# A change to a kernel

A Trainium2 kernel in raw Bass. Each change is traced through the code before it is run; then its result is given, and at the end why.

## The inputs

From the reference program:

~~~python
D_MODEL = 1024
BATCH = 1
SEQ = 256
DEPTH = 2
CHUNK = 64
N_A = DEPTH // 2
N_B = DEPTH - N_A
RET_HEADS = 4
RET_DK = D_MODEL // RET_HEADS
RET_DV = 2 * RET_DK
RET_V = RET_HEADS * RET_DV
MLA_HEADS = 8
QK_NOPE = 128
QK_ROPE = 64
V_HEAD = 128
Q_LORA = 256
KV_LORA = 128
Q_BLOCK = 128
N_EXPERTS = 16
N_GROUPS = 4
EXPERTS_PER_GROUP = N_EXPERTS // N_GROUPS
TOP_K = 2
D_EXPERT = 512
ROPE_THETA = 10000.0
EPS = 1e-6
kernel_name = "yoco_retention_mla_grouped_moe"
_drawn_inputs = setup_inputs
def setup_inputs(seed: int = 0) -> dict:
    key = jax.random.key(seed)
    ks = jax.random.split(key, 32)
    f32 = jnp.float32
    D = D_MODEL
    def nrm(k, shape, fan_in, mult=1.0):
        return jax.random.normal(k, shape, f32) * (mult * fan_in ** -0.5)
    def gain(k, shape):
        return 1.0 + 0.02 * jax.random.normal(k, shape, f32)
    offset = jax.random.randint(ks[2], (BATCH, 1), 0, 4096, dtype=jnp.int32)
    positions = offset + jnp.arange(SEQ, dtype=jnp.int32)[None, :]
    return {
        "x": jax.random.normal(ks[0], (BATCH, SEQ, D), f32),
        "c": jax.random.normal(ks[1], (BATCH, D), f32),
        "positions": positions,
        "w_mod": nrm(ks[3], (DEPTH, D, 6 * D), D, 0.5),
        "b_mod": 0.02 * jax.random.normal(ks[4], (DEPTH, 6 * D), f32),
        "norm_mix": gain(ks[5], (DEPTH, D)),
        "norm_ffn": gain(ks[6], (DEPTH, D)),
        "ret_w_in": nrm(ks[7], (N_A, D, 2 * D + 2 * RET_V), D),
        "ret_w_out": nrm(ks[8], (N_A, RET_V, D), RET_V),
        "w_mod_kv": nrm(ks[9], (D, 2 * D), D, 0.5),
        "b_mod_kv": 0.02 * jax.random.normal(ks[10], (2 * D,), f32),
        "norm_kv": gain(ks[11], (D,)),
        "mla_w_kv_a": nrm(ks[12], (D, KV_LORA + QK_ROPE), D),
        "mla_kv_norm": gain(ks[13], (KV_LORA,)),
        "mla_w_kv_b": nrm(ks[14], (KV_LORA, MLA_HEADS * (QK_NOPE + V_HEAD)), KV_LORA),
        "mla_w_q_a": nrm(ks[15], (N_B, D, Q_LORA), D),
        "mla_q_norm": gain(ks[16], (N_B, Q_LORA)),
        "mla_w_q_b": nrm(ks[17], (N_B, Q_LORA, MLA_HEADS * (QK_NOPE + QK_ROPE)), Q_LORA),
        "mla_w_o": nrm(ks[18], (N_B, MLA_HEADS * V_HEAD, D), MLA_HEADS * V_HEAD),
        "router_w": nrm(ks[19], (D, N_EXPERTS), D),
        "router_b": 0.01 * jax.random.normal(ks[20], (N_EXPERTS,), f32),
        "moe_w_gate": nrm(ks[21], (DEPTH, N_EXPERTS, D, D_EXPERT), D),
        "moe_w_up": nrm(ks[22], (DEPTH, N_EXPERTS, D, D_EXPERT), D),
        "moe_w_down": nrm(ks[23], (DEPTH, N_EXPERTS, D_EXPERT, D), D_EXPERT),
        "final_norm": gain(ks[24], (D,)),
    }
def setup_inputs(seed=0):
    import zlib
    import numpy as np
    out = dict(_drawn_inputs(seed))
    spreads = {}
    factors = {'b_mod_kv': 4.69,
     'norm_kv': 8.0,
     'mla_kv_norm': 8.0,
     'mla_q_norm': 8.0,
     'final_norm': 2.86}
    for name, (base, spread) in spreads.items():
        noise = np.random.default_rng([zlib.crc32(name.encode()), seed]).standard_normal(out[name].shape)
        drawn = base * np.exp(spread * noise) if base else spread * noise
        out[name] = __import__('jax').numpy.asarray(drawn.astype(out[name].dtype))
    for name, factor in factors.items():
        out[name] = (out[name] * factor).astype(out[name].dtype)
    return out
~~~

## The kernel

This version passes the check below. Parts that the changes do not touch are left out, as marked.

~~~python
from contextlib import ExitStack
import numpy as np
import concourse.bass as bass
from concourse import mybir
F32 = mybir.dt.float32
I32 = mybir.dt.int32
ALU = mybir.AluOpType
ACT = mybir.ActivationFunctionType
AX = mybir.AxisListType
P = 128
D = 1024
KT = D // P
# ... lines 13 to 16 left out
MH, NOPE, ROPE, VH = 8, 128, 64, 128
HALF = ROPE // 2
QL, KVL = 256, 128
NE, NG, EG = 16, 4, 4
DE = 512
PAIRS = NE // 2
SLOTS = 64
ROUNDS = SEQ // SLOTS
CH = 64
SOFT = float(NOPE + ROPE) ** -0.5
RING = 6
C_IDENT = 0
C_TRI = C_IDENT + P
C_ONES = C_TRI + P
# ... lines 31 to 33 left out
C_ROW = C_SUM4 + NE
# ... lines 35 to 40 left out
C_ALL = C_DECAY + RH * SEQ
# ... lines 42 to 64 left out
MODV = [(0, 0), (0, 1), (0, 2), (0, 3), (0, 4), (0, 5), (2, 0), (2, 1)] + [(1, i) for i in range(6)]
FIRST_MOD = 4
# ... lines 67 to 74 stand in the diff
        FOLDED[(_v, _half)] = len(FOLDED) + 1
MOD_STORED = {}
for _v, _w in enumerate(MODV):
# ... lines 78 to 89 stand in the diff
    ROUND_MODS.append(list(range(_m, _m + MODS_PER_ROUND[_r])))
    _m += len(ROUND_MODS[-1])
    if _r >= EARLY:
        STREAM.append(("win", _r))
    if _r > EARLY:
# ... lines 95 to 111 stand in the diff
            return ctx.enter_context(nc.sbuf_tensor(name, shape, dt))
        def sem(name):
            return ctx.enter_context(nc.semaphore(name))
# ... lines 115 to 119 left out
        gate = sb("gate", [P, 4, D])
        part = sb("part", [P, 2, D])
        cst = sb("cst", [P, C_ALL])
        rows, late = acc[0:N_ROWS, 0, :], acc[0:N_LATE, 1, :]
        gains = sb("gains", [3, P])
        cols = sb("cols", [P, KT, N_ROWS])
        cols_n = sb("cols_n", [P, KT, N_ROWS])
        gcol = sb("gcol", [P, KT, N_LATE])
        gcol_n = sb("gcol_n", [P, KT, N_LATE])
        ffn_n = sb("ffn_n", [P, 2, 2, KT])
        ffn_scale = sb("ffn_scale", [P, KT])
        wrm = sb("wrm", [P, KT, 32])
        shifted = sb("shifted", [P, NE])
        fixed = sb("fixed", [P, NE])
        logit = sb("logit", [P, TT, NE])
        eps = sb("eps", [P, 1])
        lat_gain = sb("lat_gain", [P, 3])
# ... lines 137 to 142 stand in the diff
        msq, var, root, rstd = stat[:, 0:4], stat[:, 4:8], stat[:, 8:12], stat[:, 12:16]
# ... lines 144 to 147 left out
        cmp1 = sb("cmp1", [P, TT * NG * EG * EG])
# ... lines 149 to 159 left out
        row_id = sb("row_id", [P, 1], I32)
# ... lines 161 to 169 left out
        at = [0]
# ... lines 171 to 184 left out
        prod = take(1024).rearrange("p (f s) -> p f s", f=2)
        at[0] = spare
# ... lines 187 to 193 stand in the diff
        def yT(k):
# ... lines 195 to 198 left out
        at[0] = kept
# ... lines 200 to 209 left out
        at[0] = kept
        hnT = take(2048).rearrange("p (k s) -> p k s", s=SEQ)
        oT = hnT
# ... lines 213 to 227 left out
        bank = [ctx.enter_context(nc.psum_tensor(f"bank{i}", [P, 512], F32)) for i in range(8)]
        mla_bank = bank[4:] + bank[:4]
        att_bank = [mla_bank[7], mla_bank[0], mla_bank[5]]
        ident = cst[:, C_IDENT:C_IDENT + P]
        tri = cst[:, C_TRI:C_TRI + P]
        ones = cst[:, C_ONES:C_ONES + P]
        slots0 = cst[:, C_SLOT:C_SLOT + SLOTS]
        outs = [nc.dram_tensor(f"outs{l}", (2 * SEQ, D), F32, kind="Internal").ap() for l in range(2)]
        def tok(tt):
            return slice(tt * P, (tt + 1) * P)
# ... lines 238 to 241 left out
        landed = [[sem(f"landed{f}_{i}") for i in range(RING)] for f in range(2)]
# ... lines 243 to 245 left out
        x_in = [sem(f"x_in{i}") for i in range(TT)]
        small_in, pos_in, cst_in, decay_in, gb_in, fn_in, router_in = (
            sem(n) for n in ("small_in", "pos_in", "cst_in", "decay_in", "gb_in", "fn_in", "router_in"))
        raw_dve, raw_act = sem("raw_dve"), sem("raw_act")
        rows_turned, cols_copied, c_silu = (sem(n) for n in ("rows_turned", "cols_copied", "c_silu"))
        angles_ready, trig_ready = sem("angles_ready"), sem("trig_ready")
# ... lines 252 to 259 stand in the diff
            sem(n) for n in ("win_done", "rope_mult", "rope_done", "v_copied", "g_silu"))
        ret_scores, inner_ready, o_done, o_var, o_root, o_norm, yh_ready, yh_turned, yT_copied = (
            sem(n) for n in ("ret_scores", "inner_ready", "o_done", "o_var", "o_root", "o_norm",
                             "yh_ready", "yh_turned", "yT_copied"))
        mix_done, h_prod, h_ready = sem("mix_done"), sem("h_prod"), sem("h_ready")
        h_turned, ht_act, ht_dve, prep_ready, fixed_done, fixed_copied = (
# ... lines 266 to 277 left out
        kv_done, kv_act, kv_dve, qb_done, qb_act, qb_dve, kr_mult, kr_ready, qr_mult, qr_ready = (
            sem(n) for n in ("kv_done", "kv_act", "kv_dve", "qb_done", "qb_act", "qb_dve", "kr_mult",
                             "kr_ready", "qr_mult", "qr_ready"))
# ... lines 281 to 287 left out
        S = {n: sem(n) for n in MOE}
# ... lines 289 to 293 left out
            def step(self, eng, ins):
                self.n += 1
                ins.then_inc(self.s, 1)
                eng.wait_ge(self.s, self.n)
        block = ctx.enter_context(nc.Block())
        @block.sync
        def _(sp):
            def source(kind, n):
                if kind == "mod":
                    m, b = MODV[n // 2]
                    w = t["w_mod_kv"] if m == 2 else t["w_mod"][m]
                    if n < FIRST_MOD:
                        c = (1 - n % 2) * D + (n // 2) * 512
                        return w[:, c:c + 512].rearrange("(p k) n -> p k n", p=P)
                    return w[:, b * D:(b + 1) * D].rearrange("(p k) n -> p k n", p=P)[:, 4 * (n % 2):4 * (n % 2) + 4, :]
                if kind == "win":
                    b = WIN[n]
                    return t["ret_w_in"][0, :, b * 512:(b + 1) * 512].rearrange("(k p) n -> p k n", p=P)
                if kind == "wout":
                    return t["ret_w_out"][0, n * 512:(n + 1) * 512, :].rearrange("(p k) n -> p k n", p=P)
                if kind == "kva":
                    return t["mla_w_kv_a"].rearrange("(p k) n -> p k n", p=P)
                if kind == "qa":
                    return t["mla_w_q_a"][0].rearrange("(p k) n -> p k n", p=P)
                if kind == "kvb":
                    return t["mla_w_kv_b"].rearrange("(k p) n -> p k n", p=P)
                if kind == "qb":
                    return t["mla_w_q_b"][0].rearrange("(k p) n -> p k n", p=P)
                n = int(kind[2])
                return t["mla_w_o"][0, n * 512:(n + 1) * 512, :].rearrange("(k p) n -> p k n", p=P)
            def load(i, src, halves=(0, 1)):
                if len(src.shape) == 4:
                    dst = slot(i).rearrange("p (a k n) -> p a k n", a=2, k=2)
                    for f in halves:
                        sp.dma_start(dst[:, f], src[:, f]).then_inc(landed[f][i % RING], 16)
                    return
                k, n = src.shape[1], src.shape[2]
                dst = slot(i)[:, 0:k * n].rearrange("p (k n) -> p k n", k=k)
                for f in halves:
                    ks, ns = slice(0, k), slice(f * n // 2, (f + 1) * n // 2)
                    if k > 1:
                        ks, ns = slice(f * k // 2, (f + 1) * k // 2), slice(0, n)
                    sp.dma_start(dst[:, ks, ns], src[:, ks, ns]).then_inc(landed[f][i % RING], 16)
            def matrix(l, pair, j):
                w = t[("moe_w_gate", "moe_w_up", "moe_w_down")[j // 2]][l]
                w = w[bass.ds(pair * 2 + j % 2, 1)]
                if j < 4:
# ... lines 341 to 347 stand in the diff
                if (kind, n) == ("wout", 3):
                    s, v = mix_done, 4
                sp.wait_ge(s, v)
# ... lines 351 to 370 left out
            for l in range(2):
# ... lines 372 to 400 left out
                def freed(j, begun):
                    if j == 0:
                        sp.wait_ge(S["gate_done"], begun)
                    if j == 2:
                        sp.wait_ge(S["up_done"], begun * 2)
                    if j == 4:
                        sp.wait_ge(S["down_done"], begun * 2)
# ... lines 408 to 438 left out
                for f in range(2):
                    for j in range(4, 6):
                        load(base + 14 + j, matrix(l, 3, j), (f,))
                with sp.Fori(4, PAIRS) as pair:
                    begun = sp.value_load(bounds[l][0:1, bass.ds(pair, 1)], min_val=1, max_val=ROUNDS * PAIRS * (l + 1))
# ... lines 444 to 452 stand in the diff
            sp.wait_ge(stored, 16 * TT)
        @block.tensor
        def _(pe):
# ... lines 456 to 459 left out
            def keep_warm(n, b):
                for _ in range(n):
                    pe.matmul(bank[b][:], ones, cst[:, 0:512], start=True, stop=True)
# ... lines 463 to 494 left out
            def mod_fold(m):
                pe.wait_ge(mod_sum, m + 1)
                v, f = divmod(m, 2)
                for j in range(4):
# ... lines 499 to 524 stand in the diff
                for k in range(KT):
# ... lines 526 to 572 left out
            for r in range(EARLY, 12):
# ... lines 574 to 598 left out
                if r >= 4 and r % 2 == 0:
# ... lines 600 to 609 left out
                                        start=(f == 0), stop=(f == 1))
# ... lines 611 to 616 stand in the diff
                    pe.wait_ge(g_silu, 2 * hd + 2)
# ... lines 618 to 623 left out
            def wout(i, tt):
# ... lines 625 to 638 left out
            pe.wait_ge(o_norm, 8)
# ... lines 640 to 667 stand in the diff
                n = 1 + 2 * l
                def turn_h(tt, f):
                    for j in range(4):
                        k = 4 * f + j
                        at = bank[(5, 6, 7, 4)[2 * tt + f]][:, j * P:(j + 1) * P]
                        if tt == 1 and f == 1 and j >= 2:
                            at = bank[6][:, (j - 2) * P:(j - 1) * P]
# ... lines 675 to 700 left out
                for tt in range(TT):
# ... lines 702 to 708 stand in the diff
                ins.then_inc(counted, 1)
                pe.matmul(bank[4][:, 0:TT * NE], tri, chosen[:].rearrange("p t e -> p (t e)"), start=True, stop=False)
                pe.matmul(bank[4][:, NE:2 * NE], ones, chosen[:, 0, :], start=False, stop=True).then_inc(ranked, 1)
                keep_warm(1, 5)
# ... lines 713 to 718 stand in the diff
                    chosen_slots = pick_last if last else pick
                    with pe.Fori(begin, end) as u:
                        pe.wait_ge(S["picked"], u + pair + (PAIRS - 1) * l + (0 if last else 1))
# ... lines 722 to 840 left out
            def item(name, k):
# ... lines 842 to 844 left out
            kva = item("kva", 0)[:, 0:KT * 192].rearrange("p (k n) -> p k n", k=KT)
            pe.wait_ge(xn_dve, 8)
            pe.wait_ge(xn_act, 8)
            for tt in range(TT):
                for k in range(KT):
# ... lines 850 to 856 stand in the diff
                    ins = pe.matmul(mla_bank[5][:, f * SEQ:(f + 1) * SEQ], kr_w[:, f, k, :], hnT[:, k, :],
                                    start=(k == 0), stop=(k == KT - 1))
            ins.then_inc(kr_raw, 1)
            qa = item("qa", 0)[:, 0:KT * QL].rearrange("p (k n) -> p k n", k=KT)
            pe.wait_ge(xn_dve, 12)
            pe.wait_ge(xn_act, 12)
            for tt in range(TT):
                for k in range(KT):
# ... lines 865 to 872 stand in the diff
            pe.wait_ge(lat_norm, 4)
            for j in range(2):
                for tt in range(TT):
                    ins = pe.transpose(mla_bank[0][:, (2 * j + tt) * P:(2 * j + tt + 1) * P], qn[:, tt, j * P:(j + 1) * P], ident)
            ins.then_inc(lat_turned, 1)
# ... lines 878 to 883 stand in the diff
            pe.wait_ge(kr_mult, 2)
# ... lines 885 to 890 left out
            qb = item("qb", 0)[:, 0:2 * 1536].rearrange("p (k h n) -> p k h n", k=2, h=MH)
# ... lines 892 to 931 left out
            def attend(hd):
# ... lines 933 to 937 left out
# ... lines 938 to 943 stand in the diff
# ... lines 944 to 955 left out
            for i in range(2):
                w = item(f"wo{i}", 0).rearrange("p (k n) -> p k n", k=4)
# ... lines 958 to 970 stand in the diff
            A = act.activation
            act.dma_start(cst[:, 0:C_DECAY], t["constants"][:, 0:C_DECAY]).then_inc(cst_in, 16)
            act.dma_start(rows[13:15, :], t["norm_mix"]).then_inc(small_in, 16)
            act.dma_start(posi, t["positions"].to_broadcast([P, SEQ])).then_inc(pos_in, 16)
# ... lines 975 to 999 left out
            def modulate(n, dst, which, shift):
                for b in (1, 3):
                    act.wait_ge(y_turned, 2 * n + b + 1)
                    for f in range(2):
                        k = 2 * b + f
                        A(dst[:, k, :], bank[4 + b][:, f * SEQ:(f + 1) * SEQ], ACT.Identity,
                          bias=modc[:, shift + k:shift + k + 1],
# ... lines 1007 to 1009 left out
            A(cpad[:, :, 0], cols[:, :, 0], ACT.Silu).then_inc(c_silu, 1)
            squares_of(0)
            def copy_head(hd, g):
                act.wait_ge(yh_turned, 2 * hd + g + 1)
# ... lines 1014 to 1019 stand in the diff
# ... lines 1020 to 1032 left out
            for r in range(12):
# ... lines 1034 to 1050 left out
                    copy_head(hd - 1, 1)
# ... lines 1052 to 1061 stand in the diff
                    act.wait_ge(rt_sq, 3 * l + sq)
                    A(root[:, tt:tt + 1], msq[:, sq - 1:sq], ACT.Sqrt, bias=bias, scale=1.0 / D).then_inc(rt_root, 1)
                def copy_turned(b, q):
                    act.wait_ge(h_turned, 4 * l + q + 1)
                    A(xnT[:, 4 * (q % 2):4 * (q % 2) + 4, tok(q // 2)], bank[b][:].rearrange("p (k s) -> p k s", k=4), ACT.Copy).then_inc(ht_act, 1)
# ... lines 1067 to 1075 stand in the diff
                copy_turned(6, 1)
                act.wait_ge(h_ready, 4 * l + 4)
                A(y[:, 1, 512:1024], h[:, 1, 512:1024], ACT.Square, accum_out=msq[:, 2:3]).then_inc(rt_sq, 1)
# ... lines 1079 to 1113 left out
            act.dma_start(gate[:, 0, :], t["final_norm"].unsqueeze(0).to_broadcast([P, D])).then_inc(fn_in, 16)
# ... lines 1115 to 1122 stand in the diff
            for tt in range(TT):
                act.wait_ge(qa_raw, 1)
                A(qn[:, tt, :], mla_bank[6][:, tt * QL:(tt + 1) * QL], ACT.Square, accum_out=msq[:, 2 + tt:3 + tt]).then_inc(lat_sq, 1)
            act.wait_ge(lat_ms, 2)
            A(root[:, 0:4], var[:, 0:4], ACT.Sqrt).then_inc(lat_root, 1)
# ... lines 1128 to 1152 left out
            def head_out(hd):
                act.wait_ge(att_o, hd + 1)
                A(oT[:, hd, :], mla_bank[3 + hd % 2][:, 0:SEQ], ACT.Copy).then_inc(oT_ready, 1)
            head_exp(0)
            for hd in range(MH):
                if hd + 1 < MH:
                    head_exp(hd + 1)
                head_turned(hd)
# ... lines 1161 to 1166 stand in the diff
        def _(dve):
# ... lines 1168 to 1204 left out
            def scales(which, scol, gain):
                scale_steps.step(dve, dve.scalar_tensor_tensor(scale[:, which, :], modc[:, scol:scol + 8], 1.0,
                                                               gain, ALU.add, ALU.mult))
# ... lines 1208 to 1245 left out
            dve.wait_ge(angles_ready, 1)
# ... lines 1247 to 1262 stand in the diff
                    else:
# ... lines 1264 to 1278 stand in the diff
                    if MODV[v - 1] in GATES:
                        gate_store(v - 1, 1)
                elif MODV[v] in GATES:
                    gate_store(v, 0)
# ... lines 1283 to 1300 left out
            for r in range(12):
# ... lines 1302 to 1324 left out
                if r >= 4 and r % 2 == 1:
# ... lines 1326 to 1337 left out
                    for tt in range(TT):
# ... lines 1339 to 1374 stand in the diff
                    s = slice(n * 512, (n + 1) * 512)
                    dve.wait_ge(mix_done, 4 * l + i + 1)
                    dve.tensor_tensor(acc[:, tt, s], bank[banks[i]][:], gate[:, 2 * l, s], ALU.mult).then_inc(h_prod, 1)
                for i in range(3):
                    weighted(i)
                dve.wait_ge(rt_root, 2 * l + 1)
                dve.reciprocal(rstd[:, 0:1], root[:, 0:1]).then_inc(rstd_ready, 1)
                dve.wait_ge(rt_sq, 3 * l + 2)
                dve.tensor_scalar(msq[:, 3:4], msq[:, 1:2], 1.0 / D, EPS, ALU.mult, ALU.add).then_inc(rstd_ready, 1)
                weighted(3)
                dve.wait_ge(h_prod, 4 * l + 4)
                s = slice(512, 1024)
                dve.tensor_tensor(h[:, 1, s], h[:, 1, s], acc[:, 1, s], ALU.add).then_inc(h_ready, 1)
            def experts(l):
# ... lines 1389 to 1450 left out
                dve.tensor_tensor(pick.rearrange("p t (e s) -> p t e s", e=2), slots0.unsqueeze(1).unsqueeze(1).to_broadcast(four),
                                  place[:, :, 0:2].unsqueeze(3).to_broadcast(four), ALU.is_equal).then_inc(S["picked"], 1)
# ... lines 1453 to 1456 left out
                own.step(dve, dve.scalar_tensor_tensor(two_last[:, 1], rank_last, 0.5, chosen_last, ALU.is_gt, ALU.mult))
# ... lines 1458 to 1463 stand in the diff
                    dve.sem_inc(S["h_added"], 1)
# ... lines 1465 to 1502 left out
                if l == 0:
                    own.step(dve, dve.tensor_copy(boundf[:, 0:1], boundf[:, PAIRS:PAIRS + 1]))
# ... lines 1505 to 1518 stand in the diff
            dve.wait_ge(lat_root, 1)
            own.step(dve, dve.reciprocal(rstd[:, 0:4], root[:, 0:4]))
            for tt in range(TT):
                dve.tensor_scalar(cn[:, tt, :], mla_bank[4][:, tt * KVL:(tt + 1) * KVL], rstd[:, tt:tt + 1], None, ALU.mult).then_inc(lat_norm, 1)
            for tt in range(TT):
                dve.tensor_scalar(qn[:, tt, :], mla_bank[6][:, tt * QL:(tt + 1) * QL], rstd[:, 2 + tt:3 + tt], None, ALU.mult).then_inc(lat_norm, 1)
# ... lines 1525 to 1536 stand in the diff
                for i in range(2):
# ... lines 1538 to 1543 stand in the diff
            def head_max(hd):
# ... lines 1545 to 1564 left out
            for hd in range(MH):
# ... lines 1566 to 1572 stand in the diff
                inverse_rms(4, tt)
                dve.scalar_tensor_tensor(acc[:, tt, :], h[:, tt, :], rstd[:, tt:tt + 1], gate[:, 0, :],
                                         ALU.mult, ALU.mult).then_inc(h_ready, 1)
        @block.gpsimd
        def _(pool):
# ... lines 1578 to 1597 left out
            def experts(l):
# ... lines 1599 to 1607 left out
                def scatter(src, ids, landed):
                    pool.indirect_dma_start(out=outs[l], out_offset=bass.IndirectOffsetOnAxis(ap=ids, axis=0), in_=src,
                                            in_offset=None, bounds_check=2 * SEQ - 1, oob_is_err=False, engine_sem=S["issued"]).then_inc(landed, 16)
# ... lines 1611 to 1674 left out
                with pool.Fori(bound(slice(PAIRS - 1, PAIRS), PAIRS - 1), bound(slice(PAIRS, PAIRS + 1), PAIRS)) as u:
                    hold(S["info_done"], u + 2)
                    pick_of(pick_last, slot_last[:], place[:, :, NE - 2:NE]).then_inc(S["picked"], 1)
                    hold(S["picked"], (PAIRS - 1) * l + PAIRS - 1 + u + 1)
# ... lines 1679 to 1685 stand in the diff
            router_rows(0)
            experts(0)
            kva = slot(MLA_AT)[:, 0:KT * 192].rearrange("p (k n) -> p k n", k=KT)
            for f in range(2):
                pool.wait_ge(landed[f][MLA_AT % RING], 16 * (MLA_AT // RING + 1))
            for f in range(2):
                src = kva[:, :, KVL + f * HALF:KVL + (f + 1) * HALF]
# ... lines 1693 to 1729 left out
~~~

## The check

Each version is built for the chip and then run in the instruction-level simulator with its race detector on. The run must end, and the outputs must be finite and agree with the reference within bounds. A version can fail by a data race, a semaphore race, a deadlock, NaN or inf, wrong values, a read of memory that it has not written, or a refusal by the build. The simulator fills memory that was never written with NaN and refuses most reads of bytes that still belong to an earlier tile.

## Change 1, to the kernel above

~~~diff
--- before.py
+++ after.py
@@ -67,8 +67,9 @@
 N_MOD = 2 * len(MODV)
 MOD_COL = {0: 0, 1: 48, 2: 96}
 GATES = {(0, 2): 0, (0, 5): 1, (1, 2): 2, (1, 5): 3}
-ROWV = [v for v in MODV[FIRST_MOD // 2:] if v not in GATES]
-VECS = [(0, 3), (2, 0), (1, 0), (1, 3)]
+ROW_PAIRS = [(3, 4), (6, 7), (8, 9), (11, 12)]
+ROW_OF = {v: (g, r) for g, pair in enumerate(ROW_PAIRS) for r, v in enumerate(pair)}
+LATE_MOD = 20
 FOLDED = {}
 for _v, _w in enumerate(MODV):
     for _half in range(2 if _w in GATES or 2 * _v < FIRST_MOD else 1):
@@ -78,12 +79,11 @@
     for _half in range(2 if _w in GATES or 2 * _v < FIRST_MOD else 0):
         MOD_STORED[(_v, _half)] = len(MOD_STORED) + 1
 FOLDED_ALL = [max(n for (w, _), n in FOLDED.items() if w == v) for v in range(len(MODV))]
-LAST_ROW = max(v for v in range(len(MODV)) if MODV[v] not in GATES)
 N_ROWS, N_LATE = 15, 5
 WIN = [0, 2, 1, 3] + [b for h in range(RH) for b in (4 + h, 8 + h)]
 EARLY = 3
 STREAM = [("mod", 0), ("mod", 1), ("win", 0), ("win", 1), ("win", 2), ("mod", 2), ("mod", 3)]
-MODS_PER_ROUND = (0, 0, 1, 3, 2, 2, 2, 2, 2, 2, 2, 2)
+MODS_PER_ROUND = (0, 0, 0, 1, 2, 2, 2, 2, 2, 2, 2, 1)
 ROUND_MODS = []
 _m = FIRST_MOD
 for _r in range(12):
@@ -95,17 +95,17 @@
         STREAM += [("mod", m) for m in ROUND_MODS[-1]]
     elif _r == EARLY:
         STREAM += [("mod", m) for m in range(FIRST_MOD, _m)]
-LAST_MODS = list(range(_m, N_MOD))
-STREAM += [("wout", i) for i in range(3)] + [("mod", m) for m in LAST_MODS[:3]] + [("wout", 3)]
-STREAM += [("mod", m) for m in LAST_MODS[3:]]
+assert _m == LATE_MOD
+STREAM += [("wout", i) for i in range(4)]
 N_RET = len(STREAM)
 OUTSIDE = 4
 ARENA = 11520
-MOE_AT = [N_RET, N_RET + 6 * PAIRS - OUTSIDE + 6]
 MLA_AT = N_RET + 6 * PAIRS - OUTSIDE
-MLA_ITEMS = ["kva", "qa", "kvb", "qb", "wo0", "wo1"]
+MLA_ITEMS = [("kva", 0), ("qa", 0), ("kvb", 0), ("qb", 0)] + [("mod", m) for m in range(LATE_MOD, LATE_MOD + 6)]
+MLA_ITEMS += [("wo0", 0), ("wo1", 0)] + [("mod", m) for m in range(LATE_MOD + 6, N_MOD)]
+MOE_AT = [N_RET, MLA_AT + len(MLA_ITEMS)]
 AT = {item: i for i, item in enumerate(STREAM)}
-AT.update({(name, 0): MLA_AT + i for i, name in enumerate(MLA_ITEMS)})
+AT.update({item: MLA_AT + i for i, item in enumerate(MLA_ITEMS)})
 def build_kernel(nc, t, out):
     with ExitStack() as ctx:
         def sb(name, shape, dt=F32):
@@ -137,6 +137,8 @@
         cpad = sb("cpad", [P, KT, 32])
         modc = sb("modc", [P, 112])
         scale = sb("scale", [P, 5, KT])
+        turned = sb("turned", [P, len(ROW_PAIRS), 2, KT])
+        row_late = sb("row_late", [64, 512])
         wr = sb("wr", [P, KT, 32])
         br = sb("br", [P, NE])
         stat = sb("stat", [P, 32])
@@ -187,7 +189,7 @@
         qT = take(2048).rearrange("p (k s) -> p k s", s=SEQ)
         kT = take(2048).rearrange("p (k s) -> p k s", s=SEQ)
         vh = take(2048).rearrange("p (b t n) -> p b t n", b=2, t=TT)
-        modrow = prod[0:64, 0, :]
+        row_tile = [prod[0:64, 0, :], prod[0:64, 1, :], prod[0:64, 0, :], row_late[:]]
         on, sg = acc[:, :, 0:512], acc[:, :, 512:1024]
         yTs = [y[:].rearrange("p t d -> p (t d)").rearrange("p (k s) -> p k s", s=SEQ),
                yT_late]
@@ -252,8 +254,8 @@
         dstep = sem("dstep")
         squares, meansq, roots, y_ready = (sem(n) for n in ("squares", "meansq", "roots", "y_ready"))
         y_turned, xn_dve, xn_act = sem("y_turned"), sem("xn_dve"), sem("xn_act")
-        scales_ready, rows_copied, vecs_turned, vecs_ready = (
-            sem(n) for n in ("scales_ready", "rows_copied", "vecs_turned", "vecs_ready"))
+        scales_ready, rows_copied, vecs_turned, vecs_ready, vecs_in, ffn_added = (
+            sem(n) for n in ("scales_ready", "rows_copied", "vecs_turned", "vecs_ready", "vecs_in", "ffn_added"))
         mod_step, mod_sum, mod_folded, mod_stored = (
             sem(n) for n in ("mod_step", "mod_sum", "mod_folded", "mod_stored"))
         win_done, rope_mult, rope_done, v_copied, g_silu = (
@@ -341,7 +343,7 @@
                     return w.rearrange("e (p k) n -> p (e k) n", p=P)
                 return w.rearrange("e (a p k) n -> p (e a) k n", p=P, a=2)
             def released(i):
-                kind, n = STREAM[i] if i < N_RET else (MLA_ITEMS[i - MLA_AT], 0)
+                kind, n = STREAM[i] if i < N_RET else MLA_ITEMS[i - MLA_AT]
                 s, v = {"mod": (mod_sum, n + 1), "win": (win_done, 2 * n + 2), "wout": (wo_used, n + 1),
                         "kva": (kr_raw, 1), "qa": (qa_raw, 1), "kvb": (kv_done, 8), "qb": (qb_done, 6),
                         "wo0": (wo_used, 4), "wo1": (mix_done, 8)}[kind]
@@ -444,9 +446,12 @@
                     reload(base + 14, pair, begun)
                 if l == 0:
                     total = sp.value_load(bounds[l][0:1, PAIRS:PAIRS + 1], min_val=PAIRS, max_val=ROUNDS * PAIRS * (l + 1))
-                    for j, kind in enumerate(MLA_ITEMS):
-                        freed(j, total)
-                        load(MLA_AT + j, source(kind, 0))
+                    for j, (kind, n) in enumerate(MLA_ITEMS):
+                        if j < RING:
+                            freed(j, total)
+                        else:
+                            released(MLA_AT + j - RING)
+                        load(MLA_AT + j, source(kind, n))
             for tt in range(TT):
                 sp.wait_ge(h_ready, 8 + tt + 1)
                 sp.dma_start(out[0, tok(tt), :], acc[:, tt, :]).then_inc(stored, 16)
@@ -499,26 +504,38 @@
                     o = bank[(6, 6, 4, 5)[m]][:, 4 * f + j:4 * f + j + 1]
                     ins = pe.matmul(o, part[:, v, f * 512 + j * P:f * 512 + (j + 1) * P], ones[:, 0:1], start=True, stop=True)
                 ins.then_inc(mod_folded, 1)
-            def gate_sum(v, n):
-                if v > FIRST_MOD // 2 or n:
+            def gate_sum(v, n, b=None):
+                if b is None and (v > FIRST_MOD // 2 or n):
                     pe.wait_ge(mod_stored, MOD_STORED[(v, n)] - 1)
-                pe.matmul(bank[5][:], ones, part[:, v % 2, n * 512:(n + 1) * 512], start=True, stop=True).then_inc(mod_folded, 1)
+                b = bank[5] if b is None else b
+                pe.matmul(b[:], ones, part[:, v % 2, n * 512:(n + 1) * 512], start=True, stop=True).then_inc(mod_folded, 1)
+            def row_sum(v, b):
+                pe.wait_ge(mod_sum, 2 * v + 2)
+                at = C_ROW + P - 1 - ROW_OF[v][1]
+                for g in range(2):
+                    ins = pe.matmul(b[32 * g:32 * g + 32, :], cst[:, at:at + 32], part[:, v % 2, g * 512:(g + 1) * 512],
+                                    start=(ROW_OF[v][1] == 0), stop=(ROW_OF[v][1] == 1))
+                ins.then_inc(mod_folded, 1)
             def mod_gather(m):
                 v, half = divmod(m, 2)
                 if half == 0:
                     if MODV[v - 1] in GATES and 2 * (v - 1) >= FIRST_MOD:
                         gate_sum(v - 1, 1)
                     return
-                pe.wait_ge(mod_sum, m + 1)
                 if MODV[v] in GATES:
+                    pe.wait_ge(mod_sum, m + 1)
                     gate_sum(v, 0)
                     return
-                row = ROWV.index(MODV[v])
-                at = C_ROW + P - 1 - row
-                for g in range(2):
-                    ins = pe.matmul(bank[4][32 * g:32 * g + 32, :], cst[:, at:at + 32], part[:, v % 2, g * 512:(g + 1) * 512],
-                                    start=(row == 0), stop=(v == LAST_ROW))
-                ins.then_inc(mod_folded, 1)
+                g, r = ROW_OF[v]
+                if g and r == 0:
+                    pe.wait_ge(rows_copied, g)
+                row_sum(v, bank[4])
+            def turn_ffn(g, b):
+                pe.wait_ge(rows_copied, g + 1)
+                for k in range(KT):
+                    ins = pe.matmul(b[:, 2 * k:2 * k + 2], row_tile[g][:, (k % 4) * P:(k % 4 + 1) * P],
+                                    ident[0:64, 32 * (k // 4):32 * (k // 4) + 2], start=True, stop=True)
+                ins.then_inc(vecs_turned, 1)
             keep_warm(3, 7)
             for tt in range(TT):
                 pe.wait_ge(y_ready, tt + 1)
@@ -611,6 +628,9 @@
                     ins.then_inc(ret_scores, 1)
                 for m in ROUND_MODS[r]:
                     mod_gather(m)
+                if r == 9:
+                    pe.wait_ge(mod_stored, MOD_STORED[(5, 1)])
+                    turn_ffn(0, bank[5])
                 if r >= 4 and r % 2 == 0 and hd:
                     turn_head(hd - 1, 1)
                 if r >= 4 and r % 2 == 1:
@@ -640,28 +660,14 @@
             wout(0, 1).then_inc(wo_used, 1)
             turn_head(3, 1)
             wout(1, 1).then_inc(wo_used, 1)
-            mod_gather(LAST_MODS[0])
             wout(2, 0)
-            mod_gather(LAST_MODS[1])
             wout(2, 1).then_inc(wo_used, 1)
-            mod_gather(LAST_MODS[2])
             pe.wait_ge(yT_copied, 8)
             wout(3, 0)
-            for m in LAST_MODS[3:]:
-                mod_gather(m)
-            pe.wait_ge(rows_copied, 1)
-            for k in range(KT):
-                for g in range(2):
-                    ins = pe.matmul(bank[6][64 * g:64 * g + 64, 8 * k:8 * k + 8], modrow[:, k::KT],
-                                    ident[0:64, 32 * g:32 * g + 8], start=True, stop=True)
-            for k in range(KT):
-                ins = pe.matmul(bank[6][:, 64 + 8 * k:72 + 8 * k], modrow[:, (k % 4) * P:(k % 4 + 1) * P],
-                                ident[0:64, 32 * (k // 4):32 * (k // 4) + 8], start=True, stop=True)
-            ins.then_inc(vecs_turned, 1)
-            gate_sum(len(MODV) - 1, 1)
             wout(3, 1)
             def fixed_logits(l, b):
                 pe.wait_ge(prep_ready, l + 1)
+                pe.wait_ge(rows_copied, 3 + l)
                 pe.matmul(b[:, 0:NE], ones, shifted[:], start=True, stop=True).then_inc(fixed_done, 1)
             fixed_logits(0, bank[4])
             def experts(l):
@@ -702,7 +708,12 @@
                     ins = pe.matmul(bank[6][:, tt * NE:(tt + 1) * NE], parts[:, tok(tt)],
                                     cst[:, C_SUM4:C_SUM4 + NE], start=True, stop=True)
                 ins.then_inc(logits, 1)
-                keep_warm(2, 7)
+                if l == 0:
+                    keep_warm(2, 7)
+                else:
+                    pe.wait_ge(mod_sum, N_MOD)
+                    gate_sum(13, 0, bank[1])
+                    gate_sum(13, 1, bank[2])
                 pe.wait_ge(chosen_ready, l + 1)
                 for tt in range(TT):
                     ins = pe.matmul(bank[7][:, 0:NE], ones, chosen[:, tt, :], start=(tt == 0), stop=(tt == 1))
@@ -713,6 +724,8 @@
                 pe.wait_ge(y_ready, 2 * n + 2)
                 pe.wait_ge(bounds_ready, l + 1)
                 pe.wait_ge(table_ready, l + 1)
+                if l:
+                    pe.wait_ge(mod_stored, MOD_STORED[(13, 1)])
                 if l == 0:
                     pe.sem_inc(S["info_done"], 1)
                 def rounds(pair, begin, end, here, w, last=False):
@@ -850,7 +863,6 @@
                     ins = pe.matmul(mla_bank[4][:, tt * KVL:(tt + 1) * KVL], hnT[:, k, tok(tt)], kva[:, k, 0:KVL],
                                     start=(k == 0), stop=(k == KT - 1))
             ins.then_inc(ck_raw, 1)
-            fixed_logits(1, mla_bank[7])
             for f in range(2):
                 pe.wait_ge(rope_w, f + 1)
                 for k in range(KT):
@@ -865,8 +877,11 @@
                     ins = pe.matmul(mla_bank[6][:, tt * QL:(tt + 1) * QL], xnT[:, k, tok(tt)], qa[:, k, :],
                                     start=(k == 0), stop=(k == KT - 1))
             ins.then_inc(qa_raw, 1)
+            pe.wait_ge(mod_sum, LATE_MOD + 2)
+            pe.wait_ge(kr_mult, 2)
+            gate_sum(10, 0, mla_bank[5])
+            gate_sum(10, 1, mla_bank[3])
             pe.wait_ge(lat_norm, 2)
-            pe.wait_ge(fixed_copied, 2)
             for tt in range(TT):
                 ins = pe.transpose(mla_bank[7][:, tok(tt)], cn[:, tt, :], ident)
             ins.then_inc(lat_turned, 1)
@@ -878,6 +893,8 @@
             kvb = item("kvb", 0)[:, 0:2048].rearrange("p (h n) -> p h n", h=MH)
             pe.wait_ge(ckT_ready, 1)
             for b in range(4):
+                if b == 2:
+                    pe.wait_ge(mod_stored, MOD_STORED[(10, 1)])
                 for j in range(2):
                     ins = pe.matmul(mla_bank[1 + b][:, j * SEQ:(j + 1) * SEQ], kvb[:, 2 * b + j, 0:NOPE], ckT, start=True, stop=True)
                 ins.then_inc(kv_done, 1)
@@ -938,6 +955,8 @@
                 pe.matmul(b[:, 0:P], v[:, 0, :], probT[:, hd % 2, 0:P], start=True, stop=True)
                 pe.matmul(b[:, P:SEQ], v[:, 0, :], probT[:, hd % 2, P:SEQ], start=True, stop=False)
                 pe.matmul(b[:, P:SEQ], v[:, 1, :], probT[:, hd % 2, SEQ:SEQ + P], start=False, stop=True).then_inc(att_o, 1)
+            pe.wait_ge(qr_mult, 4)
+            row_sum(11, mla_bank[6])
             pe.wait_ge(qb_act, 2)
             pe.wait_ge(qb_dve, 2)
             pe.wait_ge(qr_ready, 2)
@@ -958,13 +977,19 @@
                 for tt in range(TT):
                     for n in range(2):
                         for kk in range(4):
-                            ins = pe.matmul(mla_bank[(5, 6, 7, 0)[2 * tt + n]][:], oT[:, 4 * i + kk, tok(tt)],
+                            ins = pe.matmul(mla_bank[(5, 7, 0, 4)[2 * tt + n]][:], oT[:, 4 * i + kk, tok(tt)],
                                             w[:, kk, n * 512:(n + 1) * 512],
                                             start=(i == 0 and kk == 0), stop=(i == 1 and kk == 3))
                         if i == 1:
                             ins.then_inc(mix_done, 1)
                         elif tt == 1 and n == 1:
                             ins.then_inc(wo_used, 1)
+                        if (i, tt, n) == (0, 1, 0):
+                            row_sum(12, mla_bank[6])
+                        if (i, tt, n) == (1, 0, 0):
+                            turn_ffn(3, mla_bank[2])
+                        if (i, tt, n) == (1, 1, 0):
+                            fixed_logits(1, mla_bank[3])
             experts(1)
         @block.scalar
         def _(act):
@@ -1014,6 +1039,17 @@
                 k = 4 * hd + 2 * g
                 A(yTs[k // 8][:, k % 8:k % 8 + 2, :], bank[7][:].rearrange("p (k s) -> p k s", k=2),
                   ACT.Copy).then_inc(yT_copied, 1)
+            def copy_rows(g, b):
+                act.wait_ge(mod_folded, FOLDED_ALL[ROW_PAIRS[g][1]])
+                if g == 2:
+                    act.wait_ge(vecs_in, 64)
+                    act.wait_ge(vecs_turned, 1)
+                A(row_tile[g], b[0:64, :], ACT.Copy).then_inc(rows_copied, 1)
+                act.wait_ge(rows_copied, g + 1)
+                if g:
+                    act.wait_ge(vecs_in, 32 * g)
+                for r in range(2):
+                    act.dma_start(turned[:, g, r, :], row_tile[g][r:64:32, :].rearrange("g (p k) -> g p k", k=KT)).then_inc(vecs_in, 16)
             def modulate_half(f):
                 act.wait_ge(scales_ready, f + 1)
                 act.wait_ge(mod_stored, 2 * f + 2)
@@ -1052,10 +1088,11 @@
                 if r >= 4 and r % 2 == 1:
                     act.wait_ge(o_var, hd + 1)
                     A(root[:, 0:2], var[:, 0:2], ACT.Sqrt).then_inc(o_root, 1)
+                if r in (7, 9):
+                    copy_rows(0 if r == 7 else 1, bank[4])
             copy_head(3, 0)
             copy_head(3, 1)
-            act.wait_ge(mod_folded, FOLDED_ALL[LAST_ROW])
-            A(modrow, bank[4][0:64, :], ACT.Copy).then_inc(rows_copied, 1)
+            copy_rows(2, bank[4])
             def experts(l):
                 n = 1 + 2 * l
                 def root_of(tt, sq, bias):
@@ -1067,9 +1104,8 @@
                 act.wait_ge(h_ready, 4 * l + 2)
                 A(y[:, 0, :], h[:, 0, :], ACT.Square, accum_out=msq[:, 0:1]).then_inc(rt_sq, 1)
                 root_of(0, 1, eps[:])
-                if l == 0:
-                    act.wait_ge(fixed_done, 1)
-                    A(fixed[:], bank[4][:, 0:NE], ACT.Copy).then_inc(fixed_copied, 1)
+                act.wait_ge(fixed_done, l + 1)
+                A(fixed[:], bank[(4, 7)[l]][:, 0:NE], ACT.Copy).then_inc(fixed_copied, 1)
                 act.wait_ge(h_ready, 4 * l + 3)
                 A(y[:, 1, 0:512], h[:, 1, 0:512], ACT.Square, accum_out=msq[:, 1:2]).then_inc(rt_sq, 1)
                 copy_turned(5, 0)
@@ -1115,8 +1151,6 @@
             squares_of(2)
             modulate(2, hnT, 4, MOD_COL[2])
             modulate(2, xnT, 2, MOD_COL[1])
-            act.wait_ge(fixed_done, 2)
-            A(fixed[:], mla_bank[7][:, 0:NE], ACT.Copy).then_inc(fixed_copied, 1)
             for tt in range(TT):
                 act.wait_ge(ck_raw, 1)
                 A(cn[:, tt, :], mla_bank[4][:, tt * KVL:(tt + 1) * KVL], ACT.Square, accum_out=msq[:, tt:tt + 1]).then_inc(lat_sq, 1)
@@ -1161,6 +1195,7 @@
                 if hd:
                     head_out(hd - 1)
             head_out(MH - 1)
+            copy_rows(3, mla_bank[6])
             experts(1)
             squares_of(4)
         @block.vector
@@ -1247,16 +1282,17 @@
             own.step(dve, dve.scalar_tensor_tensor(crem, rem, -1.0, rem, ALU.mult, ALU.max))
             dve.tensor_scalar(crem, crem, -1.0, float(np.pi / 2), ALU.mult, ALU.add).then_inc(angles_ready, 1)
             steps = Count(mod_step)
-            def mod_main(m):
+            def mod_main(m, ks=(0, 1, 2, 3)):
                 v, half = divmod(m, 2)
                 i = AT[("mod", m)]
                 w = slot(i).rearrange("p (k n) -> p k n", k=4)
                 o = part[:, v % 2, :]
-                for f in range(2):
-                    dve.wait_ge(landed[f][i % RING], 16 * (i // RING + 1))
-                if half == 0:
-                    dve.wait_ge(mod_folded, FOLDED_ALL[v - 2])
-                for k in range(4):
+                if ks[0] == 0:
+                    for f in range(2):
+                        dve.wait_ge(landed[f][i % RING], 16 * (i // RING + 1))
+                    if half == 0:
+                        dve.wait_ge(mod_folded, FOLDED_ALL[v - 2])
+                for k in ks:
                     c = cpad[:, 4 * half + k, 0:1]
                     if half == 0 and k == 0:
                         ins = dve.tensor_scalar(o, w[:, k, :], c, None, ALU.mult)
@@ -1264,15 +1300,35 @@
                         ins = dve.scalar_tensor_tensor(o, w[:, k, :], c, o, ALU.mult, ALU.add)
                     if half == 0 or k < 3:
                         steps.step(dve, ins)
+                if ks[-1] < 3:
+                    return
                 if half == 0:
                     dve.sem_inc(mod_sum, 1)
                 else:
                     ins.then_inc(mod_sum, 1)
-            def gate_store(v, n):
+            def gate_store(v, n, b=None):
                 dve.wait_ge(mod_folded, FOLDED[(v, n)])
                 dve.wait_ge(gb_in, 16 * 4)
                 o = gate[:, GATES[MODV[v]], n * 512:(n + 1) * 512]
-                dve.tensor_tensor(o, bank[5][:], o, ALU.add).then_inc(mod_stored, 1)
+                b = bank[5] if b is None else b
+                dve.tensor_tensor(o, b[:], o, ALU.add).then_inc(mod_stored, 1)
+            def vectors(g, bias):
+                c = (MOD_COL[0] + 3 * KT, MOD_COL[2], MOD_COL[1], MOD_COL[1] + 3 * KT)[g]
+                dve.wait_ge(vecs_in, 32 * (g + 1))
+                dve.tensor_tensor(modc[:, c:c + 16].rearrange("p (r k) -> p r k", r=2), turned[:, g], bias.rearrange("p k v -> p v k"),
+                                  ALU.add).then_inc(vecs_ready, 1)
+                dve.wait_ge(vecs_ready, g + 1)
+            def ffn_vectors(l, b):
+                dve.wait_ge(vecs_turned, l + 1)
+                own.step(dve, dve.tensor_tensor(ffn_n[:, l], b[:, 0:16].rearrange("p (k r) -> p r k", r=2),
+                                                cols_n[:, :, 4 + 6 * l:6 + 6 * l].rearrange("p k v -> p v k"), ALU.add))
+            def router_prep(l):
+                own.step(dve, dve.scalar_tensor_tensor(ffn_scale[:], ffn_n[:, l, 1], 1.0, gcol_n[:, :, 2 + l], ALU.add, ALU.mult))
+                dve.wait_ge(router_in, 32)
+                own.step(dve, dve.tensor_tensor(wrm[:], wr[:], ffn_scale[:].unsqueeze(2).to_broadcast([P, KT, 32]), ALU.mult))
+                moved = cmp1[:, 0:KT * NE].rearrange("p (k e) -> p k e", e=NE)
+                own.step(dve, dve.tensor_tensor(moved, wr[:, :, 0:NE], ffn_n[:, l, 0].unsqueeze(2).to_broadcast([P, KT, NE]), ALU.mult))
+                dve.tensor_reduce(shifted[:], moved.rearrange("p k e -> p e k"), AX.X, ALU.add).then_inc(prep_ready, 1)
             def mod_store(m):
                 v, half = divmod(m, 2)
                 if half == 0:
@@ -1339,36 +1395,14 @@
                         dve.wait_ge(o_norm, 2 * hd + tt + 1)
                         dve.wait_ge(g_silu, 2 * hd + tt + 1)
                         dve.tensor_tensor(on[:, tt, :], on[:, tt, :], sg[:, tt, :], ALU.mult).then_inc(yh_ready, 1)
-            for i, m in enumerate(LAST_MODS):
-                mod_main(m)
-                if i:
-                    mod_store(m - 1)
-            mod_store(LAST_MODS[-1])
-            dve.wait_ge(vecs_turned, 1)
-            for w, b in VECS:
-                c = MOD_COL[w] + KT * b
-                n = ROWV.index((w, b))
-                src = bank[6][:, 0:64].rearrange("p (k r) -> p r k", k=KT)[:, n:n + 2]
-                bias = (gcol[:, :, 0:2] if w == 2 else cols[:, :, 1 + 6 * w + b:3 + 6 * w + b]).rearrange("p k v -> p v k")
-                dve.tensor_tensor(modc[:, c:c + 16].rearrange("p (r k) -> p r k", r=2), src, bias, ALU.add).then_inc(vecs_ready, 1)
-            dve.wait_ge(vecs_ready, 4)
+            vectors(0, cols[:, :, 4:6])
             scales(1, MOD_COL[0] + 32, gcol[:, :, 2])
+            ffn_vectors(0, bank[5])
+            router_prep(0)
+            vectors(1, gcol[:, :, 0:2])
+            scales(4, MOD_COL[2] + 8, gcol[:, :, 4])
+            vectors(2, cols[:, :, 7:9])
             scales(2, MOD_COL[1] + 8, cols[:, :, 14])
-            scales(3, MOD_COL[1] + 32, gcol[:, :, 3])
-            scales(4, MOD_COL[2] + 8, gcol[:, :, 4])
-            for w in range(2):
-                n = ROWV.index((w, 3))
-                src = bank[6][:, 64:128].rearrange("p (k r) -> p r k", k=KT)[:, n:n + 2]
-                own.step(dve, dve.tensor_tensor(ffn_n[:, w], src, cols_n[:, :, 4 + 6 * w:6 + 6 * w].rearrange("p k v -> p v k"), ALU.add))
-            def router_prep(l):
-                own.step(dve, dve.scalar_tensor_tensor(ffn_scale[:], ffn_n[:, l, 1], 1.0, gcol_n[:, :, 2 + l], ALU.add, ALU.mult))
-                dve.wait_ge(router_in, 32)
-                own.step(dve, dve.tensor_tensor(wrm[:], wr[:], ffn_scale[:].unsqueeze(2).to_broadcast([P, KT, 32]), ALU.mult))
-                moved = cmp1[:, 0:KT * NE].rearrange("p (k e) -> p k e", e=NE)
-                own.step(dve, dve.tensor_tensor(moved, wr[:, :, 0:NE], ffn_n[:, l, 0].unsqueeze(2).to_broadcast([P, KT, NE]), ALU.mult))
-                dve.tensor_reduce(shifted[:], moved.rearrange("p k e -> p e k"), AX.X, ALU.add).then_inc(prep_ready, 1)
-            router_prep(0)
-            gate_store(len(MODV) - 1, 1)
             def mixed(l, banks):
                 def weighted(i):
                     tt, n = i // 2, i % 2
@@ -1458,6 +1492,9 @@
                 own.step(dve, dve.tensor_reduce(in_last[:].rearrange("p t f -> p f t"), two_last, AX.X, ALU.add))
                 own.step(dve, dve.tensor_tensor(in_last[:], in_last[:], cst[:, C_BACK:C_BACK + 2 * TT].rearrange("p (t f) -> p t f", f=2), ALU.mult))
                 dve.tensor_scalar(back_id[:], in_last[:], float(NO_ROW), None, ALU.add).then_inc(back_ready, 1)
+                if l:
+                    gate_store(13, 0, bank[1])
+                    gate_store(13, 1, bank[2])
                 dve.wait_ge(bounds_ready, l + 1)
                 if l == 0:
                     dve.sem_inc(S["yg_ready"], 2)
@@ -1505,14 +1542,16 @@
             mixed(0, (0, 1, 2, 3))
             experts(0)
             normed(2)
-            router_prep(1)
             modulate(2, hnT, 4, MOD_COL[2])
             modulate(2, xnT, 2, MOD_COL[1])
+            mod_main(20)
+            mod_main(21)
             dve.wait_ge(kr_raw, 1)
             for i in range(2):
                 w = trig[:, 1, i:i + 1, :].to_broadcast([P, 2, SEQ])
                 dve.tensor_tensor(mprod[:, i, :].rearrange("p (f s) -> p f s", f=2),
                                   mla_bank[5][:].rearrange("p (f s) -> p f s", f=2), w, ALU.mult).then_inc(kr_mult, 1)
+            mod_main(22)
             dve.wait_ge(lat_sq, 4)
             dve.tensor_scalar(var[:, 0:2], msq[:, 0:2], 1.0 / KVL, EPS, ALU.mult, ALU.add).then_inc(lat_ms, 1)
             dve.tensor_scalar(var[:, 2:4], msq[:, 2:4], 1.0 / QL, EPS, ALU.mult, ALU.add).then_inc(lat_ms, 1)
@@ -1525,12 +1564,15 @@
             dve.wait_ge(lat_turned, 2)
             for j in range(2):
                 dve.tensor_scalar(qaT[:, j, :], mla_bank[0][:, j * SEQ:(j + 1) * SEQ], lat_gain[:, 1 + j:2 + j], None, ALU.mult).then_inc(qaT_ready, 1)
+            gate_store(10, 0, mla_bank[5])
+            gate_store(10, 1, mla_bank[3])
             for b in (2, 4):
                 dve.wait_ge(kv_done, b)
                 dve.tensor_copy(knT[:, 2 * (b - 1):2 * b, :], mla_bank[b][:].rearrange("p (k s) -> p k s", k=2)).then_inc(kv_dve, 1)
             for b in (1, 3):
                 dve.wait_ge(kv_done, 4 + b + 1)
                 dve.tensor_copy(vm[:, b // 2, 512:1024], mla_bank[(5, 6, 7, 0)[b]][:]).then_inc(kv_dve, 1)
+            mod_main(23, (0, 1))
             dve.wait_ge(kr_ready, 5)
             for f in range(2):
                 dve.wait_ge(qb_done, 1 + f)
@@ -1538,6 +1580,7 @@
                     w = trig[:, 1, i:i + 1, :].to_broadcast([P, 2, SEQ])
                     dve.tensor_tensor(mprod[:, 2 * f + i, :].rearrange("p (f s) -> p f s", f=2),
                                       mla_bank[5 + f][:].rearrange("p (f s) -> p f s", f=2), w, ALU.mult).then_inc(qr_mult, 1)
+            mod_main(23, (2, 3))
             for b in (2, 4):
                 dve.wait_ge(qb_done, 2 + b)
                 dve.tensor_copy(qnT[:, 2 * (b - 1):2 * b, :], mla_bank[b][:].rearrange("p (k s) -> p k s", k=2)).then_inc(qb_dve, 1)
@@ -1566,7 +1609,13 @@
                 head_scale(hd)
                 if hd + 2 < MH:
                     head_max(hd + 2)
-            mixed(1, (1, 2, 3, 4))
+            for m in range(24, N_MOD):
+                mod_main(m)
+            vectors(3, cols[:, :, 10:12])
+            scales(3, MOD_COL[1] + 32, gcol[:, :, 3])
+            ffn_vectors(1, mla_bank[2])
+            router_prep(1)
+            mixed(1, (1, 3, 4, 0))
             experts(1)
             dve.wait_ge(fn_in, 16)
             for tt in range(TT):
@@ -1679,7 +1728,7 @@
                     pool.tensor_scalar(slot_last[:], slot_last[:], float(SLOTS), None, ALU.add).then_inc(S["slots_ready"], 1)
                     hold(S["slots_ready"], PAIRS * l + PAIRS - 1 + u + 1)
                     pool.sem_inc(S["row_ready"], 1)
-                    scatter(part[:, 0, :], row_id[:, 0:1], S["scattered"])
+                    scatter(gate[:, 1, :], row_id[:, 0:1], S["scattered"])
                     hold(S["scattered"], u * 16 + 16 * (l + 2))
                 pool.sem_inc(S["slots_ready"], 1)
             into_h(0)
~~~

### Trace

1. The diff in order.
   - Constants: `ROW_PAIRS`, `ROW_OF` and `LATE_MOD` replace `ROWV`/`VECS`. `MODS_PER_ROUND` changes and mods 20..27 move into `MLA_ITEMS`, which shifts `MLA_AT` and `MOE_AT`.
   - SBUF: adds `turned` and `row_late`. `row_tile` reuses `prod` halves.
   - Semaphores: adds `vecs_in` and `ffn_added`.
   - SP: `released` takes pairs, and the MLA loads go past one ring.
   - PE: `row_sum`, `turn_ffn`, late `gate_sum` and moved `fixed_logits(1)`. Output projection banks become (5,7,0,4).
   - ACT: `copy_rows` with DMAs, and the fixed copy moves into `experts`.
   - DVE: partial `mod_main`, `vectors`, `ffn_vectors`, late mods, late gate stores.
   - Pool: the last scatter's source becomes `gate[:, 1, :]`.

2. Schedule arithmetic. The new tuple sums to 16, so `_m` is 4 + 16 = 20 and the assert holds. Rounds take r3: 4; r4: 5,6; r7: 11,12; r8: 13,14; r9: 15,16; r10: 17,18; r11: 19. `FOLDED_ALL` for v = 0..13 is 2,4,6,7,8,10,11,12,13,14,16,17,18,20. `MOD_STORED` gives (5,1)=8, (10,0)=9, (10,1)=10, (13,1)=12.

3. Does PE's increment order match? Row v3 folds at m7 (7), v4 at m9 (8), v5 at m11 and m12 (9,10), v6 at 13, v7 at 15, v8 at 17, v9 at 19 (14). Then `gate_sum(10)` makes 15,16, `row_sum(11)` 17, `row_sum(12)` 18, and v13 19,20. They agree.

4. Bank 4 across row pairs: can v6 (start=True) overwrite pair 0? PE has `pe.wait_ge(rows_copied, g)` with g=1, and ACT copies at the end of r7 after `mod_folded` 8. For v8 it waits for 2, supplied at the end of r9. After v9, `fixed_logits(0, bank[4])` waits `rows_copied` 3. ACT's r7 tail needs `o_var` of that round, not PE's r8. No cycle appears in the printed lines.

5. `row_tile[0]` and `[2]` share `prod[0:64, 0, :]`. The third copy waits `vecs_in` 64 (four DMAs landed) and `vecs_turned` 1 (turn_ffn(0) done in r9), so both readers are finished. The first write now comes at r7 instead of after the rounds. `prod` is taken before `at[0] = spare`, and `qT`, `kT`, `vh` follow. Whether `prod` lies under a live `vh` is decided by lines 171 to 184, left out. This stays open.

6. `vecs_in`: each group issues two DMAs, only after `32 * g` has arrived, and DVE waits `32 * (g + 1)`. The Trainium skill's DMA page says an intermediate count tells nothing. Here every threshold is the full sum of all DMAs issued up to its group, and the next group's are issued only after that sum has arrived, so the sharing is sound.

7. DMA layout: the source is `row_tile[g][r:64:32, :]`, two partitions of 512 seen as [2,64,8], and the destination is [128,8]. Both hold 1024 elements, and d = 512g + 8p + k lands at partition 64g + p, column k. That equals the removed `modrow[:, k::KT]` placement. The source steps partitions only in dim 0. Equal counts with unequal ranks depend on the builder.

8. `turn_ffn`: K=64 rows, all written by the copy of `b[0:64, :]`. The output is 16 columns, with r at column 2k+r. `ffn_vectors` reads `(k r)`, which matches. Bank 5 had gate 5; PE waits `mod_stored` 8 first. After that no `gate_sum` uses bank 5, and DVE reads it before `mixed(0)`, hence before the `h_ready` that turns need. Bias slices 4:6, 7:9, 10:12 and modc starts 24, 96, 48, 72 are right.

9. Ring. N_RET = 7 + 9 + 16 + 4 = 36, MLA_AT = 80, MOE_AT = [36, 94]. Slots of 80+j equal those of 74+j, the last pair's matrices, so `freed(j, total)` still fits. Then mod22 waits `kr_raw`, mod23 `qa_raw`, mod24 `kv_done` 8, mod25 `qb_done` 6, wo0 `mod_sum` 21, wo1 22, mod26 23, mod27 24. DVE does mod22 only after `kr_raw`; mod23 needs `qa_raw`, which PE reaches without mod22. No cycle. `MOE_AT[1]` is 94 as before; `MOE_AT[0]` changes residue from 2 to 0, and its users are left out.

10. `part` reuse: mod 20 writes half 0 after folded 13, mod 22 half 1 after 14, mod 24 half 0 after 16, mod 26 half 1 after 17. Each waits for its reader. PE's `row_sum(11)` waits `mod_sum` 24, and DVE finishes 23 after `qr_mult` without waiting on PE. Fine.

11. Late gate 10: banks mla5 = bank 1 and mla3 = bank 7. `kr_mult` 2 frees bank 1; `xn_act` 12 covers ACT's last read of bank 7. The following reuse of mla3 (b == 2) waits `mod_stored` 10, which also covers mla5. DVE stores after `qaT`, whose inputs PE issued earlier. No deadlock.

12. Output projection uses banks 1,3,4,0, and `mixed(1, (1, 3, 4, 0))` agrees. Does mla4 hold head 7's output when (tt1,n1) starts? No wait stands inside the `for i` loop although i=1 reads oT 4..7, so the `oT_ready` wait has to precede the loop. mla2 and mla3 are then free too. Rows 11 and 12 accumulate in mla6, outside the `att_bank` list.

13. Pool's scatter source. The last loop has no wait for expert output between `row_ready` and the scatter, so it looks like a placeholder; row_id's values are not printed. `gate[:, 1, :]` is finite, written by gate 5's store, and only read later. It also keeps the scatter off `part`, which mod 20 rewrites. If the scatter did carry data, values would be wrong; the missing wait speaks against that.

14. Fixed logits of layer 1 sit in bank 7, and ACT now copies them after the first root. `turn_h(1, 0)` also targets bank 7. Is it held by `fixed_copied` 2? The old `pe.wait_ge(fixed_copied, 2)` is gone; any remaining wait is in lines 675 to 700, left out. The PSUM page calls a PE write against an ACT read in one bank and quadrant a collision, so this matters. For layer 0 some wait must guard bank 4 before turn (1,1); whether it stands before (1,0) with value `l + 1` cannot be read.

15. Gate 13: PE waits `mod_sum` 28, then writes banks 1 and 2. Bank 1 was read by `weighted(0)`, bank 2 by `copy_rows(3)`, both before `h_ready` and `rows_copied` 4. DVE stores before its `bounds_ready` wait, and PE waits 12 before rounds. Closed.

16. DVE tail: mod 24..27 landed, then `vectors(3)` needs `vecs_in` 128. ACT issues it after folded 18, which PE gives at (0,1,0) from `mod_sum` 26. PE's `turn_ffn(3)` needs `rows_copied` 4, and `fixed_logits(1)` needs `prep_ready` 2. The chain is acyclic. `scales` now run 1,4,2,3; no printed wait counts them beyond the step itself.

17. Weighing. Every printed count, bank and ring slot agrees. Open points are the bank 7 copy against `turn_h(1, 0)` (a possible race), `prod` under live data, and the DMA shape. The riskiest new access closed on the page is the rewrite of `row_tile[2]`, held by `act.wait_ge(vecs_turned, 1)` and `act.wait_ge(vecs_in, 64)`. The forecast is a pass, with a data race on bank 7 the likeliest alternative.

Verdict before the run: it passes the check (chance of passing: 63 in 100).

### Result

The version passed the check. It also gave the right result on a Trainium2 chip.

## Why change 1 passed

A near version failed with a data race:

~~~text
PsumBankConflict: PSUM bank conflict (core 0): PE WRITE(bank4) and the earlier Activation READ(bank4) both use PSUM bank 4, partitions 0-31, and nothing orders them: the earlier instruction is Activation instruction #63 and engine PE is only synchronized with Activation instructions through #62.
Prior Instruction I-3232 : ACT Activation wait:S[vecs_turned]>=1 out=[dt.float32@arena_set+3456:[[11520, 64], [1, 512]]] in=[dt.float32@bank4_set:[[512, 64], [1, 512]], 0, 1, 0] func=ActivationFunctionType.Copy  update:S[rows_copied]++1
[cut]
~~~

From that version to this one:

~~~diff
--- before.py
+++ after.py
@@ -668,4 +668,5 @@
             def fixed_logits(l, b):
                 pe.wait_ge(prep_ready, l + 1)
+                pe.wait_ge(rows_copied, 3 + l)
                 pe.matmul(b[:, 0:NE], ones, shifted[:], start=True, stop=True).then_inc(fixed_done, 1)
             fixed_logits(0, bank[4])
@@ -1728,5 +1729,5 @@
                     hold(S["slots_ready"], PAIRS * l + PAIRS - 1 + u + 1)
                     pool.sem_inc(S["row_ready"], 1)
-                    scatter(part[:, 0, :], row_id[:, 0:1], S["scattered"])
+                    scatter(gate[:, 1, :], row_id[:, 0:1], S["scattered"])
                     hold(S["scattered"], u * 16 + 16 * (l + 2))
                 pool.sem_inc(S["slots_ready"], 1)
~~~

The easiest place to break is PSUM bank 4 after the retention rounds. `copy_rows(2, bank[4])` reads it on ACT, and PE then writes it in `fixed_logits(0, bank[4])`. The old kernel ordered this pair with `pe.wait_ge(rows_copied, 1)` before turning the rows; the change deletes that block. `pe.wait_ge(prep_ready, l + 1)` cannot replace it. On DVE, `router_prep(0)` runs after `vectors(0, ...)` and before `vectors(1, ...)` and `vectors(2, ...)`, so `prep_ready` 1 rests on the first row pair and says nothing of the third copy.

`pe.wait_ge(rows_copied, 3 + l)` closes it: the third copy makes the count 3. The near version lacks that line. Its message names an ACT Copy from bank 4 that waits `S[vecs_turned]>=1` and updates `S[rows_copied]`. Only the `g == 2` copy waits so. The PE write is likely the `fixed_logits(0, ...)` matmul; the message does not name it.

The deciding rule is in the message and on the PSUM page: two engines on one bank and quadrant must be ordered. For `l = 1` the wait adds nothing: `prep_ready` 2 follows `vectors(3, ...)`, which needs `vecs_in` 128, sent only after `rows_copied` 4.

The other differing line, the scatter source, is not tied to this message; its effect alone is not run.

The trace in hindsight. Step 4 decided it: it closed bank 4 with "`fixed_logits(0, bank[4])` waits `rows_copied` 3", the line the near version lacks. It did not say that `prep_ready` leaves the third copy unordered, and step 17 ranked the `row_tile[2]` rewrite higher.

One sentence of the trace is false. Step 12 says that no wait stands inside the `for i` loop, but `row_sum(12, ...)`, `turn_ffn(3, ...)` and `fixed_logits(1, ...)` are called there and wait for `mod_sum`, `rows_copied` and `prep_ready`, as step 16 itself uses. No wait for `oT_ready` is printed in the loop, so what is open in step 12 stays a matter of left-out lines. The counts hold. Recounted: `N_RET` 36, `MLA_AT` 80, `MOE_AT` [36, 94], folded totals up to 20, stored totals up to 12.

Steps 5, 12 and 14 rested on left-out lines, step 7 on the builder and step 13 partly on a guess about the scatter. The pass settles them for this version: the `prod` reuse, the DMA shape, the projection banks and bank 7 against `turn_h(1, 0)` raised no fault. Which hidden line guards bank 7 stays unknown.

To carry over. When a change removes a PE block that waited on an ACT copy out of a PSUM bank, find PE's next write to that bank and check that its remaining waits follow that very copy, not an earlier one in the same chain.
